# A change to a kernel

A Trainium2 kernel in raw Bass. Each change is traced through the code before it is run; then its result is given, and at the end why.

## The inputs

From the reference program:

~~~python
D_MODEL = 1024
BATCH = 1
SEQ = 1024
DEPTH = 1
N_HEADS = 8
QK_NOPE_DIM = 64
QK_ROPE_DIM = 32
QK_DIM = QK_NOPE_DIM + QK_ROPE_DIM
V_DIM = 64
Q_LORA = 256
KV_LORA = 256
ROPE_THETA = 10000.0
Q_BLOCK = 128
F_GROUPS = 4
F_GROUP_DIM = 128
F_DIM = F_GROUPS * F_GROUP_DIM
N_BRANCH = 2
IN_DIM = Q_LORA + KV_LORA + QK_ROPE_DIM + F_DIM + N_BRANCH * D_MODEL
SPLITS = (Q_LORA, Q_LORA + KV_LORA, Q_LORA + KV_LORA + QK_ROPE_DIM, Q_LORA + KV_LORA + QK_ROPE_DIM + F_DIM)
PEER_HEADS = 8
PEER_NKEYS = 128
PEER_EXPERTS = PEER_NKEYS * PEER_NKEYS
PEER_QDIM = 256
PEER_HALF = PEER_QDIM // 2
PEER_TOPK = 16
PEER_CHUNK = 128
DN_ALPHA = (2.0 * DEPTH) ** 0.25
DN_BETA = (8.0 * DEPTH) ** -0.25
LN_EPS = 1e-5
RMS_EPS = 1e-6
kernel_name = "hybrid_mla_fnet_peer_deepnorm_encoder"
_drawn_inputs = setup_inputs
def setup_inputs(seed: int = 0) -> dict:
    key = jax.random.key(seed)
    ks = jax.random.split(key, 24)
    f32 = jnp.float32
    def nrm(k, shape, scale):
        return jax.random.normal(k, shape, f32) * scale
    L = DEPTH
    return {
        'x': nrm(ks[0], (BATCH, SEQ, D_MODEL), 1.0),
        'ln0_g': 1.0 + nrm(ks[1], (D_MODEL,), 0.02),
        'ln0_b': nrm(ks[2], (D_MODEL,), 0.02),
        'w_in': nrm(ks[3], (L, D_MODEL, IN_DIM), D_MODEL ** -0.5),
        'b_in': nrm(ks[4], (L, IN_DIM), 0.02),
        'q_norm_g': 1.0 + nrm(ks[5], (L, Q_LORA), 0.02),
        'kv_norm_g': 1.0 + nrm(ks[6], (L, KV_LORA), 0.02),
        'w_uq': nrm(ks[7], (L, Q_LORA, N_HEADS * QK_DIM), Q_LORA ** -0.5),
        'w_uk': nrm(ks[8], (L, KV_LORA, N_HEADS * QK_NOPE_DIM), KV_LORA ** -0.5),
        'w_uv': nrm(ks[9], (L, KV_LORA, N_HEADS * V_DIM), DN_BETA * KV_LORA ** -0.5),
        'w_o_attn': nrm(ks[10], (L, N_HEADS * V_DIM, D_MODEL), (N_HEADS * V_DIM) ** -0.5),
        'w_fourier': nrm(ks[11], (L, F_DIM, D_MODEL), DN_BETA * F_DIM ** -0.5),
        'w_out': nrm(ks[12], (L, D_MODEL, D_MODEL), DN_BETA * D_MODEL ** -0.5),
        'b_out': nrm(ks[13], (L, D_MODEL), 0.02),
        'ln1_g': 1.0 + nrm(ks[14], (L, D_MODEL), 0.02),
        'ln1_b': nrm(ks[15], (L, D_MODEL), 0.02),
        'peer_w_q': nrm(ks[16], (L, D_MODEL, PEER_HEADS * PEER_QDIM), D_MODEL ** -0.5),
        'peer_keys': nrm(ks[17], (L, PEER_HEADS, 2, PEER_NKEYS, PEER_HALF), PEER_HALF ** -0.5),
        'peer_w_u': nrm(ks[18], (L, PEER_EXPERTS, D_MODEL), D_MODEL ** -0.5),
        'peer_w_v': nrm(ks[19], (L, PEER_EXPERTS, D_MODEL), DN_BETA),
        'ln2_g': 1.0 + nrm(ks[20], (L, D_MODEL), 0.02),
        'ln2_b': nrm(ks[21], (L, D_MODEL), 0.02),
    }
def setup_inputs(seed=0):
    import zlib
    import numpy as np
    out = dict(_drawn_inputs(seed))
    spreads = {}
    factors = {'b_in': 3.416, 'q_norm_g': 8.0, 'kv_norm_g': 8.0, 'ln2_g': 2.958, 'ln2_b': 2.748}
    for name, (base, spread) in spreads.items():
        noise = np.random.default_rng([zlib.crc32(name.encode()), seed]).standard_normal(out[name].shape)
        drawn = base * np.exp(spread * noise) if base else spread * noise
        out[name] = __import__('jax').numpy.asarray(drawn.astype(out[name].dtype))
    for name, factor in factors.items():
        out[name] = (out[name] * factor).astype(out[name].dtype)
    return out
~~~

## The kernel

This version passes the check below. Parts that the changes do not touch are left out, as marked.

~~~python
import math
from contextlib import ExitStack
import concourse.bass as bass
import numpy as np
from concourse import mybir
D = 1024
S = 1024
H, NOPE, ROPE, VD = 8, 64, 32, 64
QK = NOPE + ROPE
LORA = 256
FG, FD = 4, 128
PH, NK, HALF, TOPK = 8, 128, 128, 16
P = 128
ALPHA = 2.0 ** 0.25
LN_EPS, RMS_EPS = 1e-5, 1e-6
KD = D // P
TT = S // P
TILES = 2
GROUP = TILES * P
GROUPS = S // GROUP
SLOTS = PH * TOPK
STEPS = TILES * SLOTS
BATCH = 8
AHEAD = 16
DFT_PERIOD = 8
LEAD = 24
PAIRS = PH // 2
PSLOTS = SLOTS // PAIRS
NU = NV = 6
NAV = 2
NW = 4
EVEN, HALFK = S // 4 + 1, S // 4
WQ0, WM0, WO0, WP0 = 0, 4, 4 + 3 * KD, 4 + 4 * KD
CHUNKS = WP0 + 2 * PH
NEG = -3.0e38
A0, A_PERIOD = 0, 6
M0, M_PERIOD = 103, 6
O0 = 151
L0 = 167
K0, K_PERIOD = 179, 4
HAND1 = SLOTS - AHEAD - LEAD
HAND0 = STEPS - AHEAD - LEAD
def spread(start, gap, count):
    return tuple(start + gap * n for n in range(count))
T0, T_PERIOD = K0 + 2 * K_PERIOD + 1, 2 * K_PERIOD
K_FIRST = 3
FIRST_LISTS = [spread(K0 + a, gap, 3) for a, gap in
               ((8, 1), (14, 1), (25, 2), (32, 2), (43, 1), (50, 1), (59, 1), (66, 1))]
FIRST_ALONE = spread(K0 + 11, 1, 4)
FIRST_IDS = [spread(K0 + a, gap, 4) for a, gap in ((19, 1), (37, 1), (54, 1), (70, 1))]
US0, VS0 = K0 + 17, K0 + 27
T_LISTS = [spread(T0 + T_PERIOD * h, 1, 3) for h in range(2)] + [spread(a, 2, 3) for a in (204, 213, 221, 228, 239, 246)]
T_IDS = [spread(T0 + T_PERIOD + 3, 1, 4)] + [spread(a, 2, 4) for a in (219, 240)] + [spread(252, 1, 4)]
R_LISTS = [spread(a, 3, 3) for a in (14, 34, 52, 70, 88, 109, 125, 141)]
R_IDS = [spread(a, 2, 4) for a in (43, 79, 118, 151)]
for lists, ids, due in ((FIRST_LISTS, FIRST_IDS, US0 + TOPK), (T_LISTS, T_IDS, HAND0), (R_LISTS, R_IDS, HAND1)):
    for q in range(PAIRS):
        assert lists[2 * q][2] < lists[2 * q + 1][0] and lists[2 * q + 1][2] < ids[q][0]
        assert ids[q][3] < due + PSLOTS * q and ids[q][3] < STEPS
        assert q == 0 or ids[q - 1][3] < ids[q][0]
assert all(a[0] >= T0 + T_PERIOD * h for h, a in enumerate(T_LISTS)) and R_IDS[PAIRS - 1][3] < L0
# ... lines 62 to 64 left out
def layer_program(nc, x, lnp, w_lat, w_z, w_kr, b_lat, b_zT, b_krT, gqkv, w_uk, w_uv, b_gate, wstream,
                  peer_keys, peer_u, peer_v, ident_in, dft_mat, dft_ch, rope_tab, iota_in, mid_sign, out):
    fp32, i32, u32 = mybir.dt.float32, mybir.dt.int32, mybir.dt.uint32
    ALU, ACT, AX = mybir.AluOpType, mybir.ActivationFunctionType, mybir.AxisListType.X
    ctx = ExitStack()
    with ctx:
        def sb(name, shape, dt=fp32):
            return ctx.enter_context(nc.sbuf_tensor(name, shape, dt))
        def sem(name):
            return ctx.enter_context(nc.semaphore(name))
        hres_d = nc.dram_tensor("hres_spill", [S, D], fp32).ap()
        hT_d = nc.dram_tensor("hT_spill", [P, KD, S], fp32).ap()
        cqT_d = nc.dram_tensor("cqT_spill", [P, 2, S], fp32).ap()
        yT_d = nc.dram_tensor("yT_spill", [P, FG, S], fp32).ap()
        KT = sb("KT", [P, H, S])
        V = sb("V", [P, TT, H * VD])
        rows = sb("rows", [P, NU + NV, D])
        u_rows, v_rows = rows[:, 0:NU, :], rows[:, NU:NU + NV, :]
        wring = sb("wring", [P, NW, D])
# ... lines 84 to 92 left out
        oT = yo[:, 1, :].rearrange("p (c t) -> p c t", c=4)
        cqT_g = sb("cqT_g", [P, 2, GROUP])
        o_sb = sb("o_sb", [P, H * VD])
# ... lines 96 to 102 left out
        rowsum = sb("rowsum", [P, TILES, H])
        rrow = sb("rrow", [P, TILES, H])
# ... lines 105 to 128 left out
        probs, probsT = s2_flat[:, 0, 0:S], s2_flat[:, 0, S:2 * S]
# ... lines 130 to 157 left out
        def ps(name, n):
            return ctx.enter_context(nc.psum_tensor(name, [P, n], fp32))
        acc = ps("acc", D)
        fA, fB = ps("fA", 1024), ps("fB", 1024)
        mB = ps("mB", 1024)
        m0, m1 = mB[:, 0:512], mB[:, 512:1024]
        turned_to = (mB, fA)
        front_banks = (fA[:, 0:512], fA[:, 512:1024], m0, m1)
        banks = (fA[:, 0:512], fA[:, 512:1024], fB[:, 0:512], fB[:, 512:1024])
        cos_even, cos_odd = acc[:, 0:EVEN], acc[:, 512:512 + HALFK]
        sin_both = acc[:, :].rearrange("p (b n) -> p b n", b=2)[:, :, HALFK:512]
        consts_in, ln0_in = sem("consts_in"), sem("ln0_in")
        x_in = [sem(f"x_in{i}") for i in range(2)]
        w_lat_in, w_z_in, w_kv_in, rope_in, keys_in, ln_in = (
            sem(n) for n in ("w_lat_in", "w_z_in", "w_kv_in", "rope_in", "keys_in", "ln_in"))
# ... lines 173 to 186 left out
        q_ps, q_nope, q_rope, scores_ps, row_max, probs_sb, probsT_ps, probsT_sb, pv_ps = (
            sem(n) for n in ("q_ps", "q_nope", "q_rope", "scores_ps", "row_max", "probs_sb", "probsT_ps",
                             "probsT_sb", "pv_ps"))
        o_done, oT_ps, oT_sb = (sem(n) for n in ("o_done", "oT_ps", "oT_sb"))
        gates_sb, m_done = sem("gates_sb"), sem("m_done")
        var1, std1, h1_done, h1T_ps, h1T_sb = (
            sem(n) for n in ("var1", "std1", "h1_done", "h1T_ps", "h1T_sb"))
# ... lines 194 to 202 left out
        block = ctx.enter_context(nc.Block())
        def tok(t):
            return slice(t * P, (t + 1) * P)
        def positive(v):
            return not isinstance(v, int) or v > 0
        def ring(g, i, n):
            return (g * STEPS + i) % n
        def landed(g, i, n):
            return 16 * ((g * STEPS + i) // n + 1)
        def slot_of(g, i):
            return (g + 1, i - STEPS) if i >= STEPS else (g, i)
        def has_slot(g, i, last):
            return i < STEPS and not (isinstance(g, int) and g < 0) or i >= STEPS and not last
        def used(g, c):
            return g * CHUNKS + NW + c + 1
        @block.sync
        def _(sp):
            def load(dst, src, s):
                sp.dma_start(dst, src).then_inc(s, 16)
# ... lines 222 to 237 left out
            for i in range(2, TT):
                sp.wait_ge(h0_done, i - 1)
                load(x_t[:, i % 2, :], x[tok(i), :], x_in[i % 2])
            sp.wait_ge(h0_done, TT)
            load(keys_sb, peer_keys.rearrange("c n d -> n c d"), keys_in)
            def stream(g):
                for c in range(CHUNKS):
                    sp.wait_ge(w_free, g * CHUNKS + c + 1)
                    n = 512 if c < WM0 else D
                    load(wring[:, c % NW, 0:n], wstream[c, :, 0:n], w_in_s[c % NW])
# ... lines 248 to 251 left out
        def _(pool):
            pool.wait_ge(ln0_in, 64)
            for i in range(TT):
                pool.wait_ge(h0_done, i + 1)
                if i >= 2:
                    pool.wait_ge(hres_out[i % 2], 16 * (i // 2))
                nc.gpsimd.tensor_scalar(hres_t[:, i % 2, :], h_t[:, i % 2, :], ALPHA, None, ALU.mult).then_inc(hres_made, 1)
                pool.wait_ge(hres_made, i + 1)
                nc.gpsimd.tensor_tensor(hres_t[:, i % 2, :], hres_t[:, i % 2, :], ln0[:, 2, :], ALU.add).then_inc(hres_sum, 1)
# ... lines 261 to 263 left out
            def gather_u(g, i):
                g, i = slot_of(g, i)
                if g == 0 and i == 0:
                    pool.wait_ge(first_handed, 1)
                elif i % PSLOTS == 0 or g == 0 and i == TOPK:
                    pool.wait_ge(handed, g * TILES * PAIRS + i // PSLOTS + 1)
                pool.wait_ge(u_free, g * STEPS + i + 1)
                t, s = divmod(i, SLOTS)
                pool.indirect_dma_start(
                    u_rows[:, ring(g, i, NU), :], None, peer_u,
                    bass.IndirectOffsetOnAxis(ap=ids_peer[:, t, s:s + 1], axis=0)).then_inc(u_in[ring(g, i, NU)], 16)
            def gather_v(g, i):
                g, i = slot_of(g, i)
                pool.wait_ge(scaled, g * STEPS + i + 1)
                t, s = divmod(i, SLOTS)
                pool.indirect_dma_start(
                    v_rows[:, ring(g, i, NV), :], None, peer_v,
                    bass.IndirectOffsetOnAxis(ap=ids_peer[:, t, s:s + 1], axis=0)).then_inc(v_in[ring(g, i, NV)], 16)
            def peer(g, last):
                for m in range(STEPS):
                    if has_slot(g, m + LEAD + AHEAD, last):
                        gather_u(g, m + LEAD + AHEAD)
                    if has_slot(g, m + LEAD, last):
                        gather_v(g, m + LEAD)
# ... lines 288 to 299 left out
        def _(pe):
            mm = nc.tensor.matmul
            def tr(out_, in_):
                return nc.tensor.transpose(out_, in_, ident[:, :])
# ... lines 304 to 340 left out
            for _ in range(NW):
                pe.nop().then_inc(w_free, 1)
            pe.wait_ge(latT_sb, TT)
            for half in range(2):
                for k in range(KD):
# ... lines 346 to 383 left out
            pe.wait_ge(keys_in, 16)
            pe.wait_ge(v_sb, TT)
            for b in range(4):
                if positive(b - 1):
# ... lines 388 to 395 left out
            def chunk(g, c):
                pe.wait_ge(w_in_s[c % NW], g * (16 * CHUNKS // NW) + 16 * (c // NW + 1))
                return wring[:, c % NW, :]
            def front(g, m):
                for u in range(TILES * H):
                    a = A0 + A_PERIOD * u
                    qt, h = divmod(u, H)
                    if m == a and qt == 0:
# ... lines 404 to 409 left out
                        if positive(g * H + h):
                            pe.wait_ge(q_nope, g * H + h)
                        if positive(g * H + h):
                            pe.wait_ge(q_rope, g * H + h)
                        if h == 0:
                            if positive(g * 2 * PH):
                                pe.wait_ge(s_sb, g * 2 * PH)
                        o = (h % 4) * P
                        for k in range(2):
                            last = mm(m0[:, 0:GROUP], wring[:, (c0 + k) % NW, o:o + P], cqT_g[:, k, :],
                                      start=k == 0, stop=k == 1)
                        last.then_inc(q_ps, 1)
                        if h % 4 == 3:
                            pe.drain().then_inc(w_free, 1)
                            pe.drain().then_inc(w_free, 1)
                    if m == a + 3:
                        if qt == 0:
                            pe.wait_ge(q_nope, g * H + h + 1)
                            pe.wait_ge(q_rope, g * H + h + 1)
                        if positive(g * TILES * H + u):
                            pe.wait_ge(probsT_sb, g * TILES * H + u)
                        if u == 0:
                            if positive(g * TILES):
                                pe.wait_ge(h1T_sb, g * TILES)
                            if g > 1:
                                pe.wait_ge(y_read, (g - 1) * TILES)
                        for half in range(2):
                            last = mm(fA[:, half * 512:(half + 1) * 512], qT_g[0:QK, h, tok(qt)],
                                      KT[0:QK, h, half * 512:(half + 1) * 512], start=True, stop=True)
                        last.then_inc(scores_ps, 1)
                    if m == a + 7:
                        pe.wait_ge(probs_sb, g * TILES * H + u + 1)
                        for k in range(TT):
                            last = tr(fA[:, tok(k)], probs[:, tok(k)])
                        last.then_inc(probsT_ps, 1)
                    if m == a + 10:
                        pe.wait_ge(probsT_sb, g * TILES * H + u + 1)
                        if h == 0:
                            if positive(g * TILES + qt):
                                pe.wait_ge(o_done, g * TILES + qt)
                        for k in range(TT):
                            last = mm(m1[:, h * VD:(h + 1) * VD], probsT[:, tok(k)], V[:, k, h * VD:(h + 1) * VD],
                                      start=k == 0, stop=k == TT - 1)
                        last.then_inc(pv_ps, 1)
                    if h == H - 1 and m == a + 12:
                        pe.wait_ge(o_done, g * TILES + qt + 1)
                        if positive(g * TILES + qt):
                            pe.wait_ge(oT_sb, g * TILES + qt)
                        for c in range(4):
                            last = tr(m0[:, tok(c)], o_sb[:, tok(c)])
                        last.then_inc(oT_ps, 1)
                for dc in range(KD):
                    a = M0 + M_PERIOD * dc
                    gb, yb = front_banks[dc % 2], front_banks[2 + dc % 2]
                    for j in range(2):
                        if m == a + 2 * j:
                            if dc == 0 and j == 0:
                                pe.wait_ge(hT_in, 16 + 16 * (g + 1))
                                pe.wait_ge(probsT_sb, (g + 1) * TILES * H)
                            if j == 0:
                                if positive(g * KD + dc - 1):
                                    pe.wait_ge(gates_sb, g * KD + dc - 1)
                            w = chunk(g, WM0 + 3 * dc + j)
                            for k in range(KD):
                                last = mm(gb[:, j * GROUP:(j + 1) * GROUP], w[:, tok(k)], hT_g[:, k, :],
                                          start=k == 0, stop=k == KD - 1)
                            last.then_inc(w_free, 1)
                    if m == a + 4:
                        if dc == 0:
                            pe.wait_ge(yT_in, 16 * (g + 1))
                            pe.wait_ge(oT_sb, (g + 1) * TILES)
                            if g > 0:
                                pe.wait_ge(y_read, (g - 1) * TILES + 1)
                        if positive(g * KD + dc - 1):
                            pe.wait_ge(m_done, g * KD + dc - 1)
                        w = chunk(g, WM0 + 3 * dc + 2)
                        for j, src in ((0, oT), (1, yT_g)):
# ... lines 487 to 506 left out
                for qc in range(2 * PH):
                    a = K0 + (K_PERIOD if g > 0 else K_FIRST) * qc
                    if m == a:
                        if qc == 0:
                            pe.wait_ge(h1T_sb, (g + 1) * TILES)
                        if positive(g * 2 * PH + qc - 1):
                            pe.wait_ge(qc_sb, g * 2 * PH + qc - 1)
# ... lines 514 to 540 left out
            def peer(g, i):
                g, i = slot_of(g, i)
                if i % SLOTS == 0 and positive(g * TILES + i // SLOTS):
                    pe.wait_ge(yT_sb, g * TILES + i // SLOTS)
                pe.wait_ge(scaled, NV + g * STEPS + i + 1)
                for k in range(KD):
                    last = mm(acc[:, tok(k)], av[:, i % NAV, tok(k)], ident[:, :], is_transpose=True,
                              start=i % SLOTS == 0 and k % 4 == 0, stop=i % SLOTS == SLOTS - 1, skip_group_check=True)
                last.then_inc(av_free, 1)
            def turn_back(g, t):
                pe.wait_ge(yT_sb, g * TILES + t + 1)
                pe.wait_ge((oT_sb, h1T_sb)[t], min(g + 2, GROUPS) * TILES)
                if positive(g * TILES + t):
                    pe.wait_ge(y_read, g * TILES + t)
                for k in range(KD):
                    last = mm(turned_to[t][:, tok(k)], ybuf[:, tok(k)], ident[:, :], is_transpose=True,
                              start=k % 4 == 0, stop=True, skip_group_check=True)
                last.then_inc(y_ps, 1)
# ... lines 559 to 573 left out
        def _(dve):
            v = nc.vector
            def stats(n, src, var_ready):
                for half in range(2):
                    v.bn_stats(st[:, n, 6 * half:6 * half + 6], src[:, half * 512:(half + 1) * 512])
                dve.drain()
                v.bn_aggr(mv[:, n, :], st[:, n, :])
                dve.drain()
                v.tensor_scalar(sd[:, n, 0:1], mv[:, n, 1:2], LN_EPS, None, ALU.add).then_inc(var_ready, 1)
            def normalise(n, dst, src, std_ready, count, gamma, beta, done):
                v.scalar_tensor_tensor(out=dst, in0=src, scalar=mv[:, n, 0:1], in1=gamma, op0=ALU.subtract, op1=ALU.mult)
                dve.wait_ge(std_ready, count)
                v.reciprocal(sd[:, n, 0:1], sd[:, n, 1:2])
                dve.drain()
                last = v.scalar_tensor_tensor(out=dst, in0=dst, scalar=sd[:, n, 0:1], in1=beta, op0=ALU.mult, op1=ALU.add)
                if done is not None:
                    last.then_inc(done, 1)
# ... lines 591 to 593 left out
            def latents(i):
# ... lines 595 to 597 left out
                c = c_t[:, i % 2, :]
                v.tensor_tensor(c, m0[:, :], blat, ALU.add).then_inc(lat_ms, 1)
                dve.drain()
                for j in range(2):
# ... lines 602 to 609 left out
                v.tensor_scalar(c[:, 0:LORA], c[:, 0:LORA], rq[:, 0:1], None, ALU.mult)
                v.tensor_scalar(c[:, LORA:], c[:, LORA:], rq[:, 1:2], None, ALU.mult).then_inc(lat_done, 1)
            def stats0(i):
                dve.wait_ge(x_in[i % 2], 16 * (i // 2 + 1))
                stats(i % 2, x_t[:, i % 2, :], var0)
# ... lines 615 to 642 left out
            for i in range(2):
                dve.wait_ge(hres_out[i], 16 * (TT // 2))
            dve.wait_ge(h0T_ps, TT)
            for half in range(2):
                cols = slice(half * 512, (half + 1) * 512)
# ... lines 648 to 663 left out
            for i in range(TT):
                dve.wait_ge(v_ps, i + 1)
                v.tensor_copy(V[:, i, :], (m0, m1)[i % 2][:, :]).then_inc(v_sb, 1)
            for b in range(4):
                dve.wait_ge(keys_ps, b + 1)
                v.tensor_copy(keysT[:, 4 * b:4 * b + 4, :].rearrange("p a b -> p (a b)"),
                              (m0, m1)[b % 2][:, :]).then_inc(keys_sbuf, 1)
            def topk(vals, val16, idx16):
                v.max(val16[:, 0:8], vals)
                dve.drain()
                v.max_index(idx16[:, 0:8], val16[:, 0:8], vals)
                dve.drain()
                v.match_replace(vals, val16[:, 0:8], vals, NEG)
                dve.drain()
                v.max(val16[:, 8:16], vals)
                dve.drain()
                v.max_index(idx16[:, 8:16], val16[:, 8:16], vals)
            def front(g, m):
                for u in range(TILES * H):
                    a = A0 + A_PERIOD * u
                    qt, h = divmod(u, H)
                    if m == a + 1 and qt == 0:
# ... lines 686 to 691 left out
                        v.tensor_tensor(qT_g[64:96, h, :], prod[64:96, 0, :], prod[64:96, 1, :],
                                        ALU.add).then_inc(q_rope, 1)
                        dve.drain()
                    if m == a + 4:
                        dve.wait_ge(scores_ps, g * TILES * H + u + 1)
                        v.reduce_max(nmax[:, u % 2:u % 2 + 1], fA[:, :], AX)
                        dve.drain()
                        v.tensor_scalar(nmax[:, u % 2:u % 2 + 1], nmax[:, u % 2:u % 2 + 1], -(QK ** -0.5), None,
                                        ALU.mult).then_inc(row_max, 1)
                    if m == a + 8:
                        dve.wait_ge(probsT_ps, g * TILES * H + u + 1)
                        if positive(g * TILES * H + u):
                            dve.wait_ge(pv_ps, g * TILES * H + u)
                        v.tensor_copy(probsT, fA[:, :]).then_inc(probsT_sb, 1)
                    if h == H - 1 and m == a + 11:
                        dve.wait_ge(pv_ps, g * TILES * H + u + 1)
                        if positive(g * TILES + qt):
                            dve.wait_ge(oT_ps, g * TILES + qt)
                        v.reciprocal(rrow[:, qt, :], rowsum[:, qt, :])
                        dve.drain()
                        v.tensor_tensor(o_sb[:, :].rearrange("p (h d) -> p h d", h=H),
                                        m1[:, :].rearrange("p (h d) -> p h d", h=H),
                                        rrow[:, qt, :].unsqueeze(2).to_broadcast([P, H, VD]),
                                        ALU.mult).then_inc(o_done, 1)
                for dc in range(KD):
                    if m == M0 + M_PERIOD * dc + 5:
                        dve.wait_ge(gates_sb, g * KD + dc + 1)
                        dve.wait_ge(w_free, used(g, WM0 + 3 * dc + 2))
                        v.tensor_tensor(prod[:, :, :].rearrange("p a b -> p (a b)"),
# ... lines 721 to 816 left out
            def coefs(g, k):
                g, i = slot_of(g, k * BATCH)
                k = i // BATCH
                dve.wait_ge(act_done, g * (STEPS // BATCH) + k + 1)
                if positive(g * STEPS + BATCH * (k - 1)):
                    dve.wait_ge(scaled, NV + g * STEPS + BATCH * (k - 1))
                t, s0 = divmod(k * BATCH, SLOTS)
                v.tensor_tensor(coef[:, k % 2, :], act_out[:, k % 2, :], gate_peer[:, t, s0:s0 + BATCH],
                                ALU.mult).then_inc(coef_done, 1)
            def finish(g, t):
                dve.wait_ge(y_ps, g * TILES + t + 1)
                v.scalar_tensor_tensor(out=ybuf[:, :], in0=h1_peer[:, t, :], scalar=ALPHA, in1=turned_to[t][:, :],
                                       op0=ALU.mult, op1=ALU.add).then_inc(y_read, 1)
                dve.drain()
                stats(2, ybuf, var2)
            def finish_norm(g, t):
                normalise(2, ybuf[:, :], ybuf[:, :], std2, g * TILES + t + 1, ln[:, 2, :], ln[:, 3, :], out_ready)
                dve.drain()
            def peer(g, m, last):
                if has_slot(g, m + LEAD + AHEAD, last):
                    dot(g, m + LEAD + AHEAD)
                if m % BATCH == 5 and has_slot(g, m + LEAD + BATCH, last):
                    coefs(g, (m + LEAD) // BATCH + 1)
# ... lines 840 to 864 left out
            def group(g, last):
                for m in range(STEPS):
                    peer(g, m, last)
                    for t in range(TILES):
                        if m + LEAD == (t + 1) * SLOTS + 2:
                            finish(g, t)
                        if m + LEAD == (t + 1) * SLOTS + 4:
                            finish_norm(g, t)
                    retrieve(g, 1, m, R_LISTS, R_IDS)
                    if not last:
                        front(g + 1, m)
# ... lines 876 to 879 left out
        def _(act):
# ... lines 881 to 884 left out
            def load_queries(g):
                act.dma_start(cqT_g[:, :, :], cqT_d[:, :, bass.ds(g * GROUP, GROUP)]).then_inc(q_in, 16)
                act.dma_start(rope_g[64:128, :], rope_tab[:, bass.ds(g * GROUP, GROUP)]).then_inc(q_in, 16)
            def latent_cols(i):
                act.wait_ge(latT_ps, i + 1)
                for c in range(4):
                    dst = (cqT_all, ckvT_all)[c // 2][:, c % 2, tok(i)]
                    last = s.activation(dst, m1[:, tok(c)], ACT.Copy, scale=gqk[:, c // 2, c % 2:c % 2 + 1])
                last.then_inc(latT_sb, 1)
            def sqrt0(i):
                act.wait_ge(var0, i + 1)
                s.activation(sd[:, i % 2, 1:2], sd[:, i % 2, 0:1], ACT.Sqrt).then_inc(std0, 1)
            for i in range(TT + 1):
# ... lines 898 to 902 left out
                if i < TT:
                    act.wait_ge(h0T_ps, i + 1)
                    s.activation(hT_all[:, :, tok(i)], fA[:, :].rearrange("p (k t) -> p k t", k=KD),
                                 ACT.Copy).then_inc(h0T_sb, 1)
                if i + 1 < TT:
                    sqrt0(i + 1)
                if i >= 1:
                    latent_cols(i - 1)
                if i < TT:
                    act.wait_ge(hres_sum, i + 1)
                    act.dma_start(hres_d[tok(i), :], hres_t[:, i % 2, :]).then_inc(hres_out[i % 2], 16)
            act.drain()
            act.dma_start(hT_d, hT_all[:, :, :]).then_inc(hT_in, 16)
# ... lines 916 to 923 left out
            for n in range(1, 2 * FG, 2):
                act.wait_ge(zc_ps, n + 1)
                s.activation(zcs[:, n, :], banks[n % 4], ACT.Copy).then_inc(zc_sb[1], 1)
            act.wait_ge(kr_sb, 2)
            for n in range(H):
# ... lines 929 to 934 left out
            for i in range(2):
                act.wait_ge(hres_out[i], 16 * (TT // 2))
            act.wait_ge(hT_in, 16)
            act.wait_ge(kr_all, H - 1)
            act.wait_ge(v_ps, TT)
            def front(g, m):
                if m == M0 and g + 1 < GROUPS:
                    act.wait_ge(q_rope, (g + 1) * H)
                    load_queries(g + 1)
                for u in range(TILES * H):
                    a = A0 + A_PERIOD * u
                    qt, h = divmod(u, H)
                    if m == a + 1 and qt == 0:
                        act.wait_ge(q_ps, g * H + h + 1)
                        s.activation(qT_g[0:NOPE, h, :], m0[0:NOPE, 0:GROUP], ACT.Copy).then_inc(q_nope, 1)
                    if m == a + 5:
                        act.wait_ge(row_max, g * TILES * H + u + 1)
                        if positive(g * TILES * H + u):
                            act.wait_ge(probsT_ps, g * TILES * H + u)
                        s.activation(probs, fA[:, :], ACT.Exp, bias=nmax[:, u % 2:u % 2 + 1], scale=QK ** -0.5,
                                     accum_out=rowsum[:, qt, h:h + 1]).then_inc(probs_sb, 1)
                    if h == H - 1 and m == a + 13:
                        act.wait_ge(oT_ps, g * TILES + qt + 1)
                        s.activation(oT[:, :, tok(qt)], m0[:, :].rearrange("p (c t) -> p c t", c=4),
                                     ACT.Copy).then_inc(oT_sb, 1)
                if m == A0 + A_PERIOD * (TILES * H - 1) + 4:
                    act.wait_ge(scores_ps, (g + 1) * TILES * H)
                    act.dma_start(hT_g[:, :, :], hT_d[:, :, bass.ds(g * GROUP, GROUP)]).then_inc(hT_in, 16)
                if m == M0 - 3:
                    act.dma_start(yT_g, yT_d[:, :, bass.ds(g * GROUP, GROUP)]).then_inc(yT_in, 16)
                for dc in range(KD):
                    if m == M0 + M_PERIOD * dc + 3:
# ... lines 967 to 978 left out
                for t in range(TILES):
# ... lines 980 to 982 left out
                    if m == L0 + 4 * t + 6:
                        act.wait_ge(h1T_ps, g * TILES + t + 1)
                        s.activation(hT_g[:, :, tok(t)], (fA, mB)[t][:, :].rearrange("p (k t) -> p k t", k=KD),
                                     ACT.Copy).then_inc(h1T_sb, 1)
                for qc in range(2 * PH):
                    a = K0 + (K_PERIOD if g > 0 else K_FIRST) * qc
                    if m == a + 1:
# ... lines 990 to 992 left out
                        s.activation(qcT[:, qc % 2, :], m0[:, (qc % 2) * GROUP:(qc % 2 + 1) * GROUP],
                                     ACT.Copy).then_inc(qc_sb, 1)
                    if m == a + 4:
                        act.wait_ge(s_ps, g * 2 * PH + qc + 1)
                        s.activation(S2[:, :, qc, :],
                                     m1[:, (qc % 2) * GROUP:(qc % 2 + 1) * GROUP].rearrange("p (t n) -> p t n", t=TILES),
                                     ACT.Copy).then_inc(s_sb, 1)
                gate_exp(g, 0, m, T_IDS if g > 0 else FIRST_IDS)
            def gate_exp(g, t, m, id_steps):
                for q in range(PAIRS):
                    part = slice(q * PSLOTS, (q + 1) * PSLOTS)
                    if m == id_steps[q][1]:
                        act.wait_ge(gmax_done, (g * TILES + t) * PAIRS + q + 1)
                        s.activation(gate_front[:, t, part], gate_front[:, t, part], ACT.Exp).then_inc(gexp_done, 1)
            def gelu(g, k):
                g, i = slot_of(g, k * BATCH)
                k = i // BATCH
                act.wait_ge(u_free, g * STEPS + NU + BATCH * (k + 1))
                s.activation(act_out[:, k % 2, :], dots[:, k % 2, :], ACT.Gelu).then_inc(act_done, 1)
            def scale(g, i):
                g, i = slot_of(g, i)
                if i % BATCH == 0:
                    act.wait_ge(coef_done, g * (STEPS // BATCH) + i // BATCH + 1)
                act.wait_ge(v_in[ring(g, i, NV)], landed(g, i, NV))
                act.wait_ge(av_free, g * STEPS + i + 1)
                b = i // BATCH % 2
                s.activation(av[:, i % NAV, :], v_rows[:, ring(g, i, NV), :], ACT.Copy,
                             scale=coef[:, b, i % BATCH:i % BATCH + 1]).then_inc(scaled, 1)
            def evict(g, t):
                act.wait_ge(stored, 16 * (g * TILES + t) + 16)
                act.wait_ge(av_free, NAV + g * STEPS + (t + 1) * SLOTS)
                s.activation(ybuf[:, :], acc[:, :], ACT.Copy).then_inc(yT_sb, 1)
            def finish(g, t):
                act.wait_ge(var2, g * TILES + t + 1)
                s.activation(sd[:, 2, 1:2], sd[:, 2, 0:1], ACT.Sqrt).then_inc(std2, 1)
            def store(g, t):
                act.wait_ge(out_ready, g * TILES + t + 1)
                act.dma_start(out[bass.ds(g * GROUP + t * P, P), :], ybuf[:, :]).then_inc(stored, 16)
            def dft(m):
                g, step = divmod(m, DFT_PERIOD)
                if g < FG and step == 2:
                    act.wait_ge(dft_used, g + 1)
                    s.activation(ybuf[:, 0:2 * HALFK].rearrange("p (b n) -> p b n", b=2), sin_both,
                                 ACT.Copy).then_inc(sin_sb, 1)
                if g < FG and step == 4:
                    act.wait_ge(y_done, g + 1)
                    act.dma_start(yT_d[:, g, :], y_part[:, g % 2, :]).then_inc(y_spilled[g % 2], 16)
                if m == DFT_PERIOD * FG:
                    for j in range(4):
                        act.dma_start(ln[:, j, :], lnp[3 + j:4 + j, :].to_broadcast([P, D])).then_inc(ln_in, 16)
                    for i in range(2):
                        act.wait_ge(y_spilled[i], 16 * (FG // 2))
            def gelus(g, m, last):
                if m % BATCH == 2 and has_slot(g, m + LEAD + BATCH, last):
                    gelu(g, (m + LEAD) // BATCH + 1)
# ... lines 1048 to 1075 left out
def kernel(**inputs):
# ... lines 1077 to 1081 left out
    def blocks(w):
        return np.ascontiguousarray(w.reshape(-1, P, w.shape[-1]).transpose(1, 0, 2))
# ... lines 1084 to 1111 left out
    def turn(rows, cols):
        return 2 * math.pi * ((rows[:, None] * cols[None, :]) % S) / S
# ... lines 1114 to 1120 left out
    arrays = {
# ... lines 1122 to 1142 left out
        "iota_in": np.tile(np.arange(TOPK, dtype=np.float32), (P, 1)),
# ... lines 1144 to 1147 left out
    for name, a in arrays.items():
        a = np.ascontiguousarray(a)
        feeds[f"in_{name}"] = a
        args.append(nc.dram_tensor(f"in_{name}", a.shape, mybir.dt.from_np(a.dtype), kind="ExternalInput").ap())
    args.append(nc.dram_tensor("out_h", (S, D), mybir.dt.float32, kind="ExternalOutput").ap())
# ... lines 1153 to 1156 left out
~~~

## The check

Each version is built for the chip and then run in the instruction-level simulator with its race detector on. The run must end, and the outputs must be finite and agree with the reference within bounds. A version can fail by a data race, a semaphore race, a deadlock, NaN or inf, wrong values, a read of memory that it has not written, or a refusal by the build. The simulator fills memory that was never written with NaN and refuses most reads of bytes that still belong to an earlier tile. The race detector takes semaphore waits and drains, with what follows from them, as order. Queue order serves between TensorE's matmuls and transposes, except in the row-tile case below; on another engine it does not order a compute instruction's write after an earlier compute instruction's read, whatever the distance. It also counts as data races, when nothing orders them, two engines on one PSUM bank and 32-partition quadrant, reads included; two matmuls from different row tiles of one tiling mode into one bank and quadrant; and two Pool instructions in which different Q7 cores both read or both write the same 16 partitions, the cores being counted from each operand's start partition. A wait on an engine's compute instruction covers its earlier compute instructions. Most reads of SBUF or PSUM bytes last written under another tensor's name are refused, padding included.

## Change 1, to the kernel above

~~~diff
--- before.py
+++ after.py
@@ -23,7 +23,7 @@
 BATCH = 8
 AHEAD = 16
 DFT_PERIOD = 8
-LEAD = 24
+LEAD = 32
 PAIRS = PH // 2
 PSLOTS = SLOTS // PAIRS
 NU = NV = 6
@@ -33,11 +33,11 @@
 WQ0, WM0, WO0, WP0 = 0, 4, 4 + 3 * KD, 4 + 4 * KD
 CHUNKS = WP0 + 2 * PH
 NEG = -3.0e38
-A0, A_PERIOD = 0, 6
-M0, M_PERIOD = 103, 6
-O0 = 151
-L0 = 167
-K0, K_PERIOD = 179, 4
+A0, A_PERIOD = 0, 5
+M0, M_PERIOD = 95, 6
+O0 = 143
+L0 = 159
+K0, K_PERIOD = 171, 4
 HAND1 = SLOTS - AHEAD - LEAD
 HAND0 = STEPS - AHEAD - LEAD
 def spread(start, gap, count):
@@ -45,14 +45,14 @@
 T0, T_PERIOD = K0 + 2 * K_PERIOD + 1, 2 * K_PERIOD
 K_FIRST = 3
 FIRST_LISTS = [spread(K0 + a, gap, 3) for a, gap in
-               ((8, 1), (14, 1), (25, 2), (32, 2), (43, 1), (50, 1), (59, 1), (66, 1))]
+               ((8, 1), (14, 1), (25, 2), (33, 2), (45, 2), (53, 2), (64, 2), (71, 2))]
 FIRST_ALONE = spread(K0 + 11, 1, 4)
-FIRST_IDS = [spread(K0 + a, gap, 4) for a, gap in ((19, 1), (37, 1), (54, 1), (70, 1))]
+FIRST_IDS = [spread(K0 + a, gap, 4) for a, gap in ((19, 1), (38, 1), (58, 1), (77, 1))]
 US0, VS0 = K0 + 17, K0 + 27
-T_LISTS = [spread(T0 + T_PERIOD * h, 1, 3) for h in range(2)] + [spread(a, 2, 3) for a in (204, 213, 221, 228, 239, 246)]
-T_IDS = [spread(T0 + T_PERIOD + 3, 1, 4)] + [spread(a, 2, 4) for a in (219, 240)] + [spread(252, 1, 4)]
-R_LISTS = [spread(a, 3, 3) for a in (14, 34, 52, 70, 88, 109, 125, 141)]
-R_IDS = [spread(a, 2, 4) for a in (43, 79, 118, 151)]
+T_LISTS = [spread(T0 + T_PERIOD * h, 1, 3) for h in range(2)] + [spread(a, 2, 3) for a in (198, 207, 218, 230, 238, 245)]
+T_IDS = [spread(T0 + T_PERIOD + 3, 1, 4)] + [spread(a, 2, 4) for a in (214, 236)] + [spread(250, 1, 4)]
+R_LISTS = [spread(a, 3, 3) for a in (8, 26, 44, 62, 80, 104, 120, 134)]
+R_IDS = [spread(a, 2, 4) for a in (35, 71, 113, 143)]
 for lists, ids, due in ((FIRST_LISTS, FIRST_IDS, US0 + TOPK), (T_LISTS, T_IDS, HAND0), (R_LISTS, R_IDS, HAND1)):
     for q in range(PAIRS):
         assert lists[2 * q][2] < lists[2 * q + 1][0] and lists[2 * q + 1][2] < ids[q][0]
@@ -163,6 +163,7 @@
         m0, m1 = mB[:, 0:512], mB[:, 512:1024]
         turned_to = (mB, fA)
         front_banks = (fA[:, 0:512], fA[:, 512:1024], m0, m1)
+        q_ps_at, pv_at = m0[:, 0:GROUP], (m0[:, GROUP:GROUP + VD], m0[:, GROUP + VD:GROUP + 2 * VD])
         banks = (fA[:, 0:512], fA[:, 512:1024], fB[:, 0:512], fB[:, 512:1024])
         cos_even, cos_odd = acc[:, 0:EVEN], acc[:, 512:512 + HALFK]
         sin_both = acc[:, :].rearrange("p (b n) -> p b n", b=2)[:, :, HALFK:512]
@@ -416,7 +417,7 @@
                                 pe.wait_ge(s_sb, g * 2 * PH)
                         o = (h % 4) * P
                         for k in range(2):
-                            last = mm(m0[:, 0:GROUP], wring[:, (c0 + k) % NW, o:o + P], cqT_g[:, k, :],
+                            last = mm(q_ps_at, wring[:, (c0 + k) % NW, o:o + P], cqT_g[:, k, :],
                                       start=k == 0, stop=k == 1)
                         last.then_inc(q_ps, 1)
                         if h % 4 == 3:
@@ -427,7 +428,7 @@
                             pe.wait_ge(q_nope, g * H + h + 1)
                             pe.wait_ge(q_rope, g * H + h + 1)
                         if positive(g * TILES * H + u):
-                            pe.wait_ge(probsT_sb, g * TILES * H + u)
+                            pe.wait_ge(probs_sb, g * TILES * H + u)
                         if u == 0:
                             if positive(g * TILES):
                                 pe.wait_ge(h1T_sb, g * TILES)
@@ -437,27 +438,40 @@
                             last = mm(fA[:, half * 512:(half + 1) * 512], qT_g[0:QK, h, tok(qt)],
                                       KT[0:QK, h, half * 512:(half + 1) * 512], start=True, stop=True)
                         last.then_inc(scores_ps, 1)
+                    n = g * TILES * H + u
                     if m == a + 7:
-                        pe.wait_ge(probs_sb, g * TILES * H + u + 1)
+                        pe.wait_ge(probs_sb, n + 1)
+                        if positive(n):
+                            pe.wait_ge(probsT_sb, 2 * n)
+                        if g == 0:
+                            for k in range(TT):
+                                last = tr(fB[:, tok(k)], probs[:, tok(k)])
+                            last.then_inc(probsT_ps, 2)
+                        else:
+                            for k in range(TT // 2):
+                                last = tr(m1[:, tok(k)], probs[:, tok(k)])
+                            last.then_inc(probsT_ps, 1)
+                    if m == a + 9 and g > 0:
+                        pe.wait_ge(probsT_sb, 2 * n + 1)
+                        for k in range(TT // 2):
+                            last = tr(m1[:, tok(k)], probs[:, tok(k + TT // 2)])
+                        last.then_inc(probsT_ps, 1)
+                    if m == a + 11:
+                        pe.wait_ge(probsT_sb, 2 * n + 2)
+                        if positive(n - 1):
+                            pe.wait_ge(o_done, n - 1)
                         for k in range(TT):
-                            last = tr(fA[:, tok(k)], probs[:, tok(k)])
-                        last.then_inc(probsT_ps, 1)
-                    if m == a + 10:
-                        pe.wait_ge(probsT_sb, g * TILES * H + u + 1)
-                        if h == 0:
-                            if positive(g * TILES + qt):
-                                pe.wait_ge(o_done, g * TILES + qt)
-                        for k in range(TT):
-                            last = mm(m1[:, h * VD:(h + 1) * VD], probsT[:, tok(k)], V[:, k, h * VD:(h + 1) * VD],
+                            last = mm(pv_at[u % 2], probsT[:, tok(k)], V[:, k, h * VD:(h + 1) * VD],
                                       start=k == 0, stop=k == TT - 1)
                         last.then_inc(pv_ps, 1)
-                    if h == H - 1 and m == a + 12:
-                        pe.wait_ge(o_done, g * TILES + qt + 1)
-                        if positive(g * TILES + qt):
-                            pe.wait_ge(oT_sb, g * TILES + qt)
-                        for c in range(4):
-                            last = tr(m0[:, tok(c)], o_sb[:, tok(c)])
-                        last.then_inc(oT_ps, 1)
+                    for part in range(2):
+                        if h == H - 1 and m == a + 13 + 2 * part:
+                            pe.wait_ge(o_done, n + 1)
+                            if positive(2 * (g * TILES + qt) + part):
+                                pe.wait_ge(oT_sb, 2 * (g * TILES + qt) + part)
+                            for c in range(2):
+                                last = tr(m0[:, tok(c)], o_sb[:, tok(2 * part + c)])
+                            last.then_inc(oT_ps, 1)
                 for dc in range(KD):
                     a = M0 + M_PERIOD * dc
                     gb, yb = front_banks[dc % 2], front_banks[2 + dc % 2]
@@ -465,7 +479,7 @@
                         if m == a + 2 * j:
                             if dc == 0 and j == 0:
                                 pe.wait_ge(hT_in, 16 + 16 * (g + 1))
-                                pe.wait_ge(probsT_sb, (g + 1) * TILES * H)
+                                pe.wait_ge(probsT_sb, 2 * (g + 1) * TILES * H)
                             if j == 0:
                                 if positive(g * KD + dc - 1):
                                     pe.wait_ge(gates_sb, g * KD + dc - 1)
@@ -477,7 +491,7 @@
                     if m == a + 4:
                         if dc == 0:
                             pe.wait_ge(yT_in, 16 * (g + 1))
-                            pe.wait_ge(oT_sb, (g + 1) * TILES)
+                            pe.wait_ge(oT_sb, 2 * (g + 1) * TILES)
                             if g > 0:
                                 pe.wait_ge(y_read, (g - 1) * TILES + 1)
                         if positive(g * KD + dc - 1):
@@ -549,7 +563,7 @@
                 last.then_inc(av_free, 1)
             def turn_back(g, t):
                 pe.wait_ge(yT_sb, g * TILES + t + 1)
-                pe.wait_ge((oT_sb, h1T_sb)[t], min(g + 2, GROUPS) * TILES)
+                pe.wait_ge((oT_sb, h1T_sb)[t], (2, 1)[t] * min(g + 2, GROUPS) * TILES)
                 if positive(g * TILES + t):
                     pe.wait_ge(y_read, g * TILES + t)
                 for k in range(KD):
@@ -698,20 +712,25 @@
                         dve.drain()
                         v.tensor_scalar(nmax[:, u % 2:u % 2 + 1], nmax[:, u % 2:u % 2 + 1], -(QK ** -0.5), None,
                                         ALU.mult).then_inc(row_max, 1)
+                    n = g * TILES * H + u
                     if m == a + 8:
-                        dve.wait_ge(probsT_ps, g * TILES * H + u + 1)
-                        if positive(g * TILES * H + u):
-                            dve.wait_ge(pv_ps, g * TILES * H + u)
-                        v.tensor_copy(probsT, fA[:, :]).then_inc(probsT_sb, 1)
-                    if h == H - 1 and m == a + 11:
-                        dve.wait_ge(pv_ps, g * TILES * H + u + 1)
-                        if positive(g * TILES + qt):
-                            dve.wait_ge(oT_ps, g * TILES + qt)
-                        v.reciprocal(rrow[:, qt, :], rowsum[:, qt, :])
-                        dve.drain()
-                        v.tensor_tensor(o_sb[:, :].rearrange("p (h d) -> p h d", h=H),
-                                        m1[:, :].rearrange("p (h d) -> p h d", h=H),
-                                        rrow[:, qt, :].unsqueeze(2).to_broadcast([P, H, VD]),
+                        dve.wait_ge(probsT_ps, 2 * n + (2 if g == 0 else 1))
+                        if positive(n):
+                            dve.wait_ge(pv_ps, n)
+                        if g == 0:
+                            v.tensor_copy(probsT, fB[:, :]).then_inc(probsT_sb, 2)
+                        else:
+                            v.tensor_copy(probsT[:, 0:512], m1[:, :]).then_inc(probsT_sb, 1)
+                    if m == a + 10 and g > 0:
+                        dve.wait_ge(probsT_ps, 2 * n + 2)
+                        v.tensor_copy(probsT[:, 512:1024], m1[:, :]).then_inc(probsT_sb, 1)
+                    if m == a + 12:
+                        dve.wait_ge(pv_ps, n + 1)
+                        if h == 0 and positive(g * TILES + qt):
+                            dve.wait_ge(oT_ps, 2 * (g * TILES + qt))
+                        v.reciprocal(rrow[:, qt, h:h + 1], rowsum[:, qt, h:h + 1])
+                        dve.drain()
+                        v.tensor_scalar(o_sb[:, h * VD:(h + 1) * VD], pv_at[u % 2], rrow[:, qt, h:h + 1], None,
                                         ALU.mult).then_inc(o_done, 1)
                 for dc in range(KD):
                     if m == M0 + M_PERIOD * dc + 5:
@@ -950,13 +969,14 @@
                     if m == a + 5:
                         act.wait_ge(row_max, g * TILES * H + u + 1)
                         if positive(g * TILES * H + u):
-                            act.wait_ge(probsT_ps, g * TILES * H + u)
+                            act.wait_ge(probsT_ps, 2 * (g * TILES * H + u))
                         s.activation(probs, fA[:, :], ACT.Exp, bias=nmax[:, u % 2:u % 2 + 1], scale=QK ** -0.5,
                                      accum_out=rowsum[:, qt, h:h + 1]).then_inc(probs_sb, 1)
-                    if h == H - 1 and m == a + 13:
-                        act.wait_ge(oT_ps, g * TILES + qt + 1)
-                        s.activation(oT[:, :, tok(qt)], m0[:, :].rearrange("p (c t) -> p c t", c=4),
-                                     ACT.Copy).then_inc(oT_sb, 1)
+                    for part in range(2):
+                        if h == H - 1 and m == a + 14 + 2 * part:
+                            act.wait_ge(oT_ps, 2 * (g * TILES + qt) + part + 1)
+                            s.activation(oT[:, 2 * part:2 * part + 2, tok(qt)],
+                                         m0[:, 0:GROUP].rearrange("p (c t) -> p c t", c=2), ACT.Copy).then_inc(oT_sb, 1)
                 if m == A0 + A_PERIOD * (TILES * H - 1) + 4:
                     act.wait_ge(scores_ps, (g + 1) * TILES * H)
                     act.dma_start(hT_g[:, :, :], hT_d[:, :, bass.ds(g * GROUP, GROUP)]).then_inc(hT_in, 16)
~~~

### Trace

1. Hunks in order.
- Constants: LEAD 24 to 32, A_PERIOD 6 to 5, M0/O0/L0/K0 eight steps earlier, and new FIRST, T and R step lists.
- New names: `q_ps_at` = m0 columns 0:256; `pv_at` = m0 columns 256:320 and 320:384. All three lie in one bank, the first half of mB.
- PE query projection writes `q_ps_at`.
- PE scores wait on `probs_sb` instead of `probsT_sb`.
- Probability transposes leave fA: for g == 0 into fB at a+7; for g > 0 into m1 in halves at a+7 and a+9. `probsT_ps` and `probsT_sb` now count 2 per unit.
- PV matmul moves from m1 to `pv_at[u % 2]`, at a+11, with `o_done` counted per head.
- The oT transposes are split into two parts at a+13 and a+15, in m0[0:256].
- The M0, yT and `turn_back` waits are doubled.
- DVE copies probsT from fB or m1 and scales each head's output at a+12.
- ACT exp waits on 2n; the oT copy is split at a+14 and a+16.

2. Do the module asserts hold?
- HAND0 = 256-16-32 = 208 and HAND1 = 80. T0 = 171+9 = 180.
- T_LISTS begin at 180, 188, 198, 207, 218, 230, 238, 245, against the floors 180, 188, 196, 204, 212, 220, 228, 236.
- T_IDS end at 194, 220, 242, 253, against dues 208, 240, 272, 304 and STEPS 256.
- R lists: 8..14, 26..32, ids 35..41; 44..50, 62..68, ids 71..77; 80..86, 104..110, ids 113..119; 120..126, 134..140, ids 143..149. Dues are 80, 112, 144, 176, and 149 < L0 = 159.
- FIRST_IDS end at 193, 212, 232, 251, against dues 204, 236, 268, 300. FIRST lists 33..37 precede 38, 53..57 precede 58, and 71..75 precede 77.
- Every assert is met.

3. Attention window: the last unit has a = 75, so its last ACT step is 75+16 = 91, before M0 = 95. M0 waits `probsT_sb >= 2*(g+1)*16` = 32 for g = 0; sixteen units at 2 each give 32. The yT step waits `oT_sb >= 2*(g+1)*TILES` = 4; two tiles with two parts give 4. The counts agree.

4. Could the new waits cycle?
- Scores u=1 at m=8 need `probs_sb >= 1`, from exp 0 at m=5.
- Exp 1 at m=10 needs `probsT_ps >= 2`. For g == 0 that is the transpose at m=7 (+2); for g > 0 the second half arrives at m=9.
- Transpose 1 at m=12 needs `probsT_sb >= 2`: copies at m=8, or at m=8 and m=10.
- PV 0 at m=11 needs 2, and DVE output 0 at m=12 needs `pv_ps >= 1`.
- Each wait is fed by an earlier step, so no cycle appears in the printed lines.

5. Does fA lose the data that exp reads? Scores u overwrite fA only after `probs_sb >= n`, so exp u-1 has finished, and row_max precedes that exp. `probs` is overwritten by exp u only after `probsT_ps >= 2n`, so both transposes of u-1 have read it. These removed `probsT_sb` waits are replaced properly.

6. Do accumulation groups in m0 clear one another's bits? Per the Trainium skill on PSUM, a `first_mm` clears the bits of the whole bank in the quadrants written. The projection's two matmuls are consecutive on PE, and so are the eight PV matmuls. A finished group needs no bits, and its data stays. No sum is lost.

7. The bank is now shared by three readers and writers, so their order is listed for g = 0, u = 0..2 (a = 0, 5, 10).
- PE: m=10 projection 2 into m0[0:256]; m=11 PV 0 into m0[256:320]; m=12 transposes 1; m=13 scores 2.
- ACT: m=11, `act.wait_ge(q_ps, g * H + h + 1)`, then reads `m0[0:NOPE, 0:GROUP]`, quadrants 0 and 1.
- DVE: m=11 q_rope 2, written to partitions 64:96 of `qT_g`; the read itself is in lines left out, but the increment of `q_rope` is printed.

8. What holds PV 0 until ACT has read projection 2? The full list of waits at `m == a + 11` is `pe.wait_ge(probsT_sb, 2 * n + 2)` = 2, and `o_done` only if n-1 > 0, so none here. `probsT_sb` 2 comes from the DVE copy at m=8. That copy comes before m=11 on DVE and says nothing about ACT's q_nope 2. The wait that does cover it, `pe.wait_ge(q_nope, g * H + h + 1)`, stands at a+3, m=13, two steps after PV 0. PE can therefore write bank m0 on all 128 partitions while ACT reads quadrants 0 and 1 of it. The columns differ, but the rule is bank × quadrant, and the skill's PSUM page reports collisions even on disjoint columns.

9. Could an unseen wait close it? dft is partly left out and may put PE waits between these steps, but `m == DFT_PERIOD * FG` = 32 ends it. Take u = 7: projection 7 at m=35, PV 5 at m=36. PV 5 waits `probsT_sb >= 12` (DVE copy at m=33) and `o_done >= 4` (DVE output 3 at m=27). ACT's q_nope 7 is at m=36, and DVE's q_rope 7 is at m=36 too; neither is covered. For g = 1 the latest DVE copy is u=5's second half at m=35, again earlier. The pair recurs for every u ≥ 2 with qt = 0.

10. In the old code PV wrote m1 while the projection wrote m0, so this meeting did not exist.

11. Another place: projection 7 at m=35 for g = 0 waits `q_rope >= 7`, met by DVE at m=31, while DVE output 4 reads `pv_at[0]` at m=32. PE's other waits before it reach DVE's copy 4 (m=28), row_max 5 (m=29) and q_rope 6 (m=31). That is a second unordered pair in m0. For g > 0 the a+9 wait on the first-half copy covers it.

12. A third place: PE's oT part 1 for tile 0 is at m=50, ACT reads m0 at m=51, and PV 8 at m=51 waits only `probsT_sb >= 18` and `o_done >= 7`. Nothing there waits for `oT_sb` 2.

13. Weighing: counts and lists are consistent, and no hang or stale value is met first. Three PSUM bank pairs lack order; the earliest is PV 0 against the q_nope read of head 2, and it does not depend on the left-out lines for head 7. The forecast is that the race detector reports a PSUM data race on the m0 bank.

Verdict before the run: it fails with a data race (chance of passing: 4 in 100).

### Result

The version failed with a data race.

~~~text
PsumBankConflict: PSUM bank conflict (core 0): DVE READ(mB) and the earlier PE WRITE(mB) both use PSUM bank 6, partitions 64-95, and nothing orders them: the earlier instruction is PE instruction #368 and engine DVE is only synchronized with PE instructions through #360.
Prior Instruction I-9258 :  PE Matmult out=[dt.float32@mB_set+256:[[1024, 128], [1, 64]]] in=[dt.float32@V_set+3584:[[4096, 128], [1, 64]], dt.float32@S2_set+1920:[[4096, 128], [1, 128]]] start_tensor_calc=False stop_tensor_calc=True tile_size=(128, 128) tile_position=(0, 0)  update:S[pv_ps]++1
Current Instruction I-22791 : DVE TensorTensor wait:S[q_ps]>=3 out=[dt.float32@prod_set+32768:[[512, 32], [1, 256]]] in=[dt.float32@mB_set+65536:[[1024, 32], [1, 256]], dt.float32@rope_g_set+16384:[[256, 32], [1, 256]]] op=AluOpType.mult 
~~~

## Trying a fix

Step 8 found it: PE #368 ends PV 0 (`mB_set+256`); DVE's head-2 rope read waits `q_ps` 3, known only through #360. PV must wait for `q_nope` and `q_rope`. Steps 11 and 12 name the same slip: projections need `o_done`, PV 8 needs `oT_sb`.

~~~diff
--- before.py
+++ after.py
@@ -416,4 +416,6 @@
                             if positive(g * 2 * PH):
                                 pe.wait_ge(s_sb, g * 2 * PH)
+                        if h > 2:
+                            pe.wait_ge(o_done, g * TILES * H + h - 2)
                         o = (h % 4) * P
                         for k in range(2):
@@ -461,4 +463,9 @@
                         if positive(n - 1):
                             pe.wait_ge(o_done, n - 1)
+                        if u + 2 < H:
+                            pe.wait_ge(q_nope, g * H + u + 3)
+                            pe.wait_ge(q_rope, g * H + u + 3)
+                        if h == 0 and qt > 0:
+                            pe.wait_ge(oT_sb, 2 * (g * TILES + qt))
                         for k in range(TT):
                             last = mm(pv_at[u % 2], probsT[:, tok(k)], V[:, k, h * VD:(h + 1) * VD],
~~~

PV u now follows both reads of projection u+2, projection u follows output u-3, and PV 8 follows the second oT copy, so the printed m0 accesses alternate in order. The counts reach 8 per group for q and 4 for oT. PE now waits on ACT and DVE work of its own step, so a cycle through left-out DFT or peer lines is possible; so is a later fault from the new schedule. Passing is more likely than not. Chance of passing: 73 in 100.

The patched version passed the check.

The pass confirms that the printed m0 accesses are now ordered in simulation (not run on a chip). It is a cure: PV waits for both head reads. It gives up the overlap of PV with the later head's evacuation. The `o_done` wait on projections adds order only for g = 0, and no run tested it or the `oT_sb` wait alone. Step 8 itself names only ACT's read of head 2; the DVE read that the run reported stands in step 7's list.

## Why change 1 failed

The rule is the check's and that of the Trainium skill's PSUM page: two engines on one bank and quadrant need an order, even on disjoint columns. Before the change PV wrote m1 and the projection m0, so the two never shared a bank.

By the skill a chip would be harmed when the accesses overlap: PSUM_COLLISION, status 1004, and wrong data read. Not run.

The trace in hindsight. The forecast was right, and step 8 decided it.

Step 13 is false in "the earliest is PV 0 against the q_nope read of head 2": the run met DVE's `q_rope` read, which step 7 had listed. The ACT pair lacked the same wait but was not reported. Its count of three pairs leaves that DVE read out.

The counts in steps 8, 9, 11 and 12 hold on recount. In the printed lines step 11's pair also stands, for g = 0, from projection 3 on, at m=15 against output 0 at m=12; left-out DFT waits might order those before m=32. The pairs of steps 11 and 12 were reported by no run; the patched version orders them with waits on `o_done` and `oT_sb`.

The doubt in step 9 about left-out waits was settled by the failing run only for DVE's read of head 2.

To carry over. When an output moves into a PSUM bank that another engine also accesses, list each access to that bank and quadrant in the overlapped steps, and check that waits or drains, directly or through another engine, order it before or after the new writes, since disjoint columns give no protection.
